# A change to a kernel

A Trainium2 kernel in Tile. Each change is traced through the code before it is run; then its result is given, and at the end why.

## The inputs

From the reference program:

~~~python
D_MODEL = 2048
BATCH = 1
SEQ = 256
DEPTH = 1
ATTN_WIDTH = D_MODEL // 2
ATTN_HEAD_DIM = 128
N_ATTN_HEADS = ATTN_WIDTH // ATTN_HEAD_DIM
SSM_WIDTH = D_MODEL - ATTN_WIDTH
SSM_HEAD_DIM = 64
N_SSM_HEADS = SSM_WIDTH // SSM_HEAD_DIM
N_SSM_GROUPS = 2
SSM_HEADS_PER_GROUP = N_SSM_HEADS // N_SSM_GROUPS
D_STATE = 128
SSM_CONV = 4
SSM_CHUNK = 256
SSM_CONV_CH = SSM_WIDTH + 2 * N_SSM_GROUPS * D_STATE
MOBA_BLOCK = 256
MOBA_TOPK = 3
MOBA_Q_CHUNK = 32
REL_BUCKETS = 32
REL_MAX_DIST = 128
FFN_DIM = 5632
FFN_CONV = 3
IN_COLS = 3 * ATTN_WIDTH + 2 * SSM_WIDTH + 2 * N_SSM_GROUPS * D_STATE + N_SSM_HEADS
EPS = 1e-6
GRID_W = 64
MEM_LEN = 256
NA_HEADS = 8
NA_HEAD_DIM = 128
NA_WIDTH = NA_HEADS * NA_HEAD_DIM
NA_ROWS_MAX = 8
NA_COLS = 16
MLA_HEADS = 8
MLA_Q_RANK = 512
MLA_KV_RANK = 256
MLA_NOPE_DIM = 128
MLA_ROPE_DIM = 64
MLA_V_DIM = 128
MLA_QK_DIM = MLA_NOPE_DIM + MLA_ROPE_DIM
MLA_WIDTH = MLA_HEADS * MLA_V_DIM
ROPE_THETA = 10000.0
Q_BLOCK = 128
X_HEADS = 4
def setup_inputs(seed=0):
    out = dict(first_inputs(seed))
    for name, value in second_inputs(seed + 1).items():
        if name != "x":
            out[name + "_2"] = value
    return out
def setup_inputs(seed=0):
    import zlib
    import numpy as np
    out = dict(_drawn_inputs(seed))
    spreads = {}
    factors = {'norm_mix_g': 2.761,
     'conv_ssm_b': 8.0,
     'd_skip': 4.111,
     'ssm_norm_g': 3.47,
     'norm_ffn_g': 3.278,
     'conv_ffn_b': 8.0,
     'ln_mix_2': 2.926,
     'q_norm_2': 8.0,
     'kv_norm_2': 4.916,
     'na_out_norm_2': 5.122,
     'mla_out_norm_2': 5.479,
     'ln_mem_2': 8.0,
     'mem_norm_2': 8.0,
     'ln_ffn_2': 5.037,
     'final_norm_2': 2.789}
    for name, (base, spread) in spreads.items():
        noise = np.random.default_rng([zlib.crc32(name.encode()), seed]).standard_normal(out[name].shape)
        drawn = base * np.exp(spread * noise) if base else spread * noise
        out[name] = __import__('jax').numpy.asarray(drawn.astype(out[name].dtype))
    for name, factor in factors.items():
        out[name] = (out[name] * factor).astype(out[name].dtype)
    return out
~~~

## The kernel

This version passes the check below. Parts that the changes do not touch are left out, as marked.

~~~python
from collections import defaultdict
from contextlib import ExitStack
import numpy as np
import concourse.bass as bass
import concourse.bacc as bacc
import concourse.tile as tile
from concourse import mybir
from concourse.bass_utils import run_bass_kernel_spmd
import concourse._compat as _compat
def _warn_once_fixed(msg, *args, **kwargs):
    kwargs.pop("level", None)
_compat.warn_once_per_call_stack = _warn_once_fixed
# ... lines 13 to 17 left out
F = mybir.dt.float32
R = mybir.dt.float32r
AF = mybir.ActivationFunctionType
OP = mybir.AluOpType
# ... lines 22 to 24 left out
T = 256
DM = 2048
# ... lines 27 to 31 left out
VECS = [
    ("mem_norm_2", 16), ("c", 16), ("norm_mix_g", 16), ("attn_norm_g", 8), ("conv_ssm_w", 48), ("conv_ssm_b", 12), ("ssm_norm_g", 8),
    ("norm_ffn_g", 16), ("conv_ffn_w", 264), ("conv_ffn_b", 88), ("final_norm_g", 16), ("ln_mix_2", 16),
    ("q_norm_2", 4), ("kv_norm_2", 2), ("na_out_norm_2", 8), ("mla_out_norm_2", 8), ("ln_mem_2", 16),
# ... lines 36 to 43 left out
KO_FT = [44, 40, 41, 42, 43] + list(range(24, 32))
IN1_KO = [(ft, kt) for kt in range(KT) for ft in KO_FT]
KH = KT // 2
SQ_TILES = [(ft, kt) for ft in range(16) for kt in range(KT)]
XK_TILES = [(ft, kt) for ks in (range(KH), range(KH, KT)) for ft in range(4) for kt in ks] + SQ_TILES[64:]
IN1_Z = [[(ft, kt) for ft in range(32, 40) for kt in ks] for ks in (range(KH), range(KH, KT))]
IN1_V = [[(half, kt) for half in range(2) for kt in ks] for ks in (range(KH), range(KH, KT))]
IN1_QK = [(ft, kt) for h in range(8) for ft in (h, 8 + h) for kt in range(KT)]
V_TILES = [(half, kt) for half in range(2) for kt in range(KT)]
X_TILES = [(half, kt) for half in range(4) for kt in range(KT)]
def out_tiles(lead, late, n_lead):
    t = [(ft, "b", kt) for ft in range(n_lead) for kt in lead]
    t += [(ft, "a", kt) for ft in range(n_lead) for kt in late]
    for ft in range(n_lead, 16):
        t += [(ft, "b", kt) for kt in lead] + [(ft, "a", kt) for kt in late]
    return t
OUT_TILES = out_tiles(range(8, 16), range(8), 4)
UP_TILES = [(ft, kt) for f in range(NF) for ft in (f, NF + f) for kt in range(KT)]
UP_KO = [(ft, kt) for kt in range(KT) for f in range(4) for ft in (f, NF + f)]
UP1_TILES = UP_KO + UP_TILES[len(UP_KO):]
DN_TILES = [(c, ft, kt) for c in range(NF // FC) for ft in range(16) for kt in range(c * FC, (c + 1) * FC)]
IN2_KV = [(ft, kt) for ft in (28, 29) for kt in range(KT)]
IN2_KR = [(30, kt) for kt in range(KT)]
IN2_CQ = [(ft, kt) for ft in range(24, 28) for kt in range(KT)]
IN2_QK = [(ft, kt) for h in range(8) for ft in (h, 8 + h) for kt in range(KT)]
UKV_V = [(0, 0), (0, 1), (1, 0), (1, 1)]
XO_TILES = ([(ft, kt) for ft in range(3) for kt in range(12)] + [(ft, kt) for ft in range(3) for kt in range(12, 16)]
            + [(ft, kt) for ft in range(3, 16) for kt in range(KT)])
def mla_tiles(p):
    t = [(("k", 2 * p + e), kt) for e in range(2) for kt in range(2)]
    t += [(("q", 2 * p + e), kt) for e in range(2) for kt in range(4)]
    t += [(("r", p), kt) for kt in range(4)]
    return t
def flip(t, n):
    return t.rearrange("p (b c) -> p b c", c=n)[:, :, ::-1]
class Unit:
    def __init__(self, src, width, steps):
        self.src, self.width, self.steps = src, width, steps
class Kern:
# ... lines 83 to 92 stand in the diff
    GF = 14
    PE0 = 4
    RL = 2
    ML = 4
    CS = 2
    DTD = 8
    XD = 9
    SG = 3
    SO = 9
    CBD = 6
    ND = 5
    AX = 58
    AE = 6
    def __init__(self, ctx, tc, d, out):
        self.tc, self.nc, self.d, self.out = tc, tc.nc, d, out
        e = ctx.enter_context
        self.cst = e(tc.tile_pool(name="cst", bufs=1))
        self.rawp = e(tc.tile_pool(name="rawp", bufs=self.RB))
        self.hip = e(tc.tile_pool(name="hip", bufs=self.HB))
        self.lop = e(tc.tile_pool(name="lop", bufs=self.HB))
        self.pgp = e(tc.tile_pool(name="pgp", bufs=self.NPG))
        self.hpp = e(tc.tile_pool(name="hpp", bufs=self.NHP))
        self.kpp = e(tc.tile_pool(name="kpp", bufs=7))
        self.stp = e(tc.tile_pool(name="stp", bufs=8))
        self.drp = e(tc.tile_pool(name="drp", bufs=1, space=DRAM))
        self.mmp = e(tc.tile_pool(name="mmp", bufs=4, space=PSUM))
        self.sp = e(tc.tile_pool(name="sp", bufs=2, space=PSUM))
        self.ptp = e(tc.tile_pool(name="ptp", bufs=1, space=PSUM))
        self.op = e(tc.tile_pool(name="op", bufs=1, space=PSUM))
        e(tc.manual_schedule())
        self.now = 0
# ... lines 124 to 129 stand in the diff
    def hp(self, name, shape=(128, 256), dt=F):
        return self.hpp.tile(list(shape), dt, name=name, tag="hp")
    def keep(self, name):
        return self.kpp.tile([128, T], F, name=name, tag="kp")
    def st(self, name, n=4):
        return self.stp.tile([128, 8], F, name=name, tag="st")[:, :n]
    def ps(self, pool, name):
        return {"mm": self.mmp, "S": self.sp, "PT": self.ptp, "O": self.op}[pool].tile([128, 512], F, name=name, tag=pool)
    def vec(self, name, i=0, n=1):
        o, _ = VOFF[name]
        return self.vecs[:, o + i:o + i + n]
    def later(self, delay, fn, *a):
        self.due[self.now + max(1, delay)].append((fn, a))
    def slot(self):
        self.now += 1
        for fn, a in self.due.pop(self.now, []):
            fn(*a)
    def flush(self):
        while self.due:
            self.slot()
    def run(self, stream, between):
        nc = self.nc
        raws, parts = {}, {}
        order, wait = [], []
        for i, u in enumerate(stream):
            if isinstance(u, Unit):
                n = (len(wait) + 1) // 2
                order += wait[:n] + [(i, 0)] + wait[n:] + [(i, 1)]
                wait = []
            elif u[0] == "ada":
# ... lines 160 to 168 stand in the diff
                    src = u.src if isinstance(u, Unit) else self.d["w_ada"][u[1]]
                    if st["dma"]:
                        nc.sync.dma_start(r, src)
                    else:
                        for p, (a, b) in enumerate(((0, 512), (512, 1024), (1024, DM))):
                            nc.sync.dma_start(r[:, a:b], src[:, a:b])
# ... lines 175 to 181 stand in the diff
        def split_next():
            i, h = order[st["split"]]
            u = stream[i]
            loads()
            if isinstance(u, Unit):
                r = raws[i][:, h * 1024:(h + 1) * 1024]
                hi = self.hip.tile([128, 1024], R, name="whi", tag="whi")
                lo = self.lop.tile([128, 1024], R, name="wlo", tag="wlo")
                self.nsub += 1
                eng = nc.gpsimd if self.pool_every and self.nsub % self.pool_every == 0 else nc.vector
                for a, b in (((0, 512), (512, 1024)) if self.nsub == 1 else ((0, 1024),)):
                    nc.scalar.activation(hi[:, a:b], r[:, a:b], AF.Copy)
                    eng.tensor_tensor(lo[:, a:b], r[:, a:b], hi[:, a:b].bitcast(F), op=OP.subtract)
# ... lines 195 to 201 stand in the diff
                r = raws[i][:, c]
                nc.vector.scalar_tensor_tensor(r, r, 1.0, self.sc[:, c], op0=OP.mult, op1=OP.mult,
# ... lines 204 to 210 stand in the diff
                    if u[2] is not None:
                        u[2]()
            elif not u[2]:
                u[1]()
            st["split"] += 1
            loads()
        nhalf = 0
        done = 0
        for i, u in enumerate(stream):
            if not isinstance(u, Unit):
                continue
            for h in range(2):
                while st["split"] < len(order) and done <= nhalf + self.LH:
                    if isinstance(stream[order[st["split"]][0]], Unit):
                        done += 1
                    split_next()
                nhalf += 1
                hi, lo = parts.pop((i, h))
                n = 1024 // u.width
                for s in range(n):
                    c = slice(s * u.width, (s + 1) * u.width)
                    u.steps[h * n + s](hi[:, c], lo[:, c])
                    if (s + 1) * u.width % 512 == 0:
                        self.slot()
    def _spans(self, keys):
        first, last = {}, {}
        for i, k in enumerate(keys):
            first.setdefault(k, i)
            last[k] = i
        return first, last
    def lin_b(self, src, tiles, act, evac, place=None, pair=False, pool=lambda b: "mm"):
        nc = self.nc
        keys = [t[:-1] for t in tiles]
        first, last = self._spans(keys)
        place = place or (lambda key: (key, 0))
        banks = {}
        def step(i):
            key, kt = keys[i], tiles[i][-1]
            def go(hi, lo):
# ... lines 250 to 255 left out
                nc.tensor.matmul(p, hi, a[:, 0], start=start, stop=False, skip_group_check=pair)
                nc.tensor.matmul(p, hi, a[:, 1], start=False, stop=False, skip_group_check=pair)
                nc.tensor.matmul(p, lo, a[:, 0], start=False, stop=(i == last[key]), skip_group_check=pair)
# ... lines 259 to 264 left out
        return [Unit(src[u], 128, [step(u * 16 + j) for j in range(16)]) for u in range(n)]
    def lin_a(self, src, tiles, act, evac):
# ... lines 267 to 270 left out
        def step(i):
            key, kt = tiles[i]
            def go(hi, lo):
# ... lines 274 to 276 left out
                for tb in range(2):
                    p = accs[key][tb]
                    c = slice(tb * 128, (tb + 1) * 128)
                    nc.tensor.matmul(p, a[:, 0, c], hi, start=(i == first[key]), stop=False)
                    nc.tensor.matmul(p, a[:, 0, c], lo, start=False, stop=False)
                    nc.tensor.matmul(p, a[:, 1, c], hi, start=False, stop=(i == last[key]))
                    if i == last[key]:
                        evac(key, tb, p)
            return go
        n = len(tiles) // 4
        return [Unit(src[u], 512, [step(u * 4 + j) for j in range(4)]) for u in range(n)]
    def mk_act(self, src, g=None, name="act"):
        nc = self.nc
        a = self.pg(name, (128, 2, T), R)
        if g is None:
            nc.scalar.activation(a[:, 0], src, AF.Copy)
            nc.vector.tensor_tensor(a[:, 1], src, a[:, 0].bitcast(F), op=OP.subtract)
        else:
            nc.scalar.activation(a[:, 0], src, AF.Copy, scale=g)
            nc.vector.scalar_tensor_tensor(a[:, 1], src, g, a[:, 0].bitcast(F), op0=OP.mult, op1=OP.subtract)
        return a
    def sq_add(self, sums, src, g=None, fresh=False, to=0, eng=None):
        nc = self.nc
        fresh = fresh or not sums
        t = self.hp("sq")
        if g is None:
            nc.scalar.activation(t, src, AF.Square)
        else:
            nc.scalar.activation(t, src, AF.Square, scale=g)
# ... lines 306 to 309 left out
    def ms_cols(self, accs):
        nc = self.nc
        p = self.ps("S", "ssum")
        for i, sums in enumerate(accs):
            for tb in range(2):
                for j, t in enumerate(sums):
                    nc.tensor.matmul(p[:, 2 * i + tb:2 * i + tb + 1], t[:, tb * 128:(tb + 1) * 128], self.ones[:, 0:1],
                                     start=(j == 0), stop=(j == len(sums) - 1))
        return p
    def power(self, out, src):
        self.nc.gpsimd.tensor_tensor(out, src, self.mhalf, op=OP.pow)
    def spread(self, c, name, pool=None):
        nc = self.nc
        p = self.ps("S", "rsb")
        for tb in range(2):
            nc.tensor.matmul(p[:, tb * 128:(tb + 1) * 128], c[:, tb:tb + 1].to_broadcast([128, 128]), self.ident,
                             start=True, stop=True)
        o = pool or self.hp(name)
        nc.scalar.activation(o, p[:, :T], AF.Copy)
        return o
    def norm(self, key, acc, width, wait=2, keep=False, then=None):
        nc = self.nc
        p = self.ms_cols([acc])
        c = self.cst.tile([128, 2], F, name="rc_" + key)
        nc.scalar.activation(c, p[:, :2], AF.Identity, scale=1.0 / width, bias=self.eps)
        self.power(c, c)
        self.rc[key] = c
        def second():
            self.rb[key] = self.spread(c, "rb_" + key, self.keep("rb_" + key) if keep else None)
            if then:
                then()
        if wait:
            self.later(wait, second)
        else:
            second()
    def soft(self, src, out, parts, sc=1.0):
        nc = self.nc
        m = self.st("stat", 8)
        for i, (a, b) in enumerate(parts):
            nc.vector.tensor_reduce(m[:, i:i + 1], src[:, a:b], axis=AX.X, op=OP.max, negate=True)
        mm = m[:, 0:2]
        if sc != 1.0:
            nc.vector.tensor_scalar(m[:, 2:4], m[:, 0:2], sc, None, op0=OP.mult)
            mm = m[:, 2:4]
        for i, (a, b) in enumerate(parts):
            nc.scalar.activation(out[:, a:b], src[:, a:b], AF.Exp, scale=sc, bias=mm[:, i:i + 1],
                                 accum_out=m[:, 4 + i:5 + i])
# ... lines 357 to 362 stand in the diff
        for kb in range(2):
# ... lines 364 to 375 stand in the diff
        self.consts = cst.tile([128, 704], F, name="consts")
        self.vecs = cst.tile([128, NVEC], F, name="vecs")
        self.mhalf = cst.tile([128, 2], F, name="mhalf")
        self.eps = cst.tile([128, 1], F, name="eps")
        self.x = cst.tile([128, KT, T], F, name="x")
        self.sc = cst.tile([128, DM], F, name="sc")
        self.adot = cst.tile([128, 192], F, name="adot")
        self.mod = cst.tile([128, 96], F, name="mod")
        self.ag = cst.tile([128, 32], F, name="ag")
        self.dtb = cst.tile([16, 1], F, name="dtb")
        self.al = cst.tile([128, 16], F, name="al")
        self.gg = cst.tile([128, 16], F, name="gg")
        self.ident = self.consts[:, 0:128]
        self.U = self.consts[:, 128:384]
        self.tri = self.U[:, 0:128]
        self.ones = self.U[:, 128:256]
        self.strict = self.consts[:, 384:512]
        self.perm = self.consts[:, 512:640]
        self.namask = self.consts[:, 640:704]
        zero = self.pg("zero")
        nc.vector.memset(zero, 0.0)
        warm = self.ps("mm", "warm")
        for _ in range(4):
            nc.tensor.matmul(warm, zero[:, :128], zero, start=True, stop=True)
        nc.vector.memset(self.mhalf, -0.5)
        nc.vector.memset(self.eps, EPS)
        nc.scalar.dma_start(self.vecs[:, 0:32], d["vecs"][:, 0:32])
        nc.scalar.dma_start(self.ident, d["consts"][:, 0:128])
        memt = [self.pg("memt", (128, 2, T)) for _ in range(8)]
        def load_mem(i):
            nc.sync.dma_start(memt[i], d["memT"][:, 2 * i:2 * i + 2])
        load_mem(0)
        load_mem(1)
        c = self.vec("c", 0, KT)
        nc.scalar.activation(c, c, AF.Silu)
        cb = [self.ps(pool, "cb") for pool in ("S", "S", "O", "PT")]
        for j in range(KT):
            nc.tensor.matmul(cb[j // 4][:, j % 4 * 128:j % 4 * 128 + 128], self.vec("c", j).to_broadcast([128, 128]),
                             self.ident, start=True, stop=True)
        def spread_c():
            for i in range(4):
                nc.scalar.activation(self.sc[:, i * 512:(i + 1) * 512], cb[i], AF.Copy)
# ... lines 418 to 420 left out
        def mem_acts(k0):
            for kt in range(k0, k0 + 8):
                macts[kt] = self.mk_act(memt[kt // 2][:, kt % 2], self.vec("mem_norm_2", kt))
        def mem_squares(q):
            for kt in range(4 * q, 4 * q + 4):
                self.sq_add(msum, memt[kt // 2][:, kt % 2], fresh=kt < 2, to=kt % 2, eng=(nc.gpsimd, nc.vector)[kt % 2])
            if q == 3:
                self.later(4, lambda: self.norm("mem", msum, DM, wait=2, keep=True))
# ... lines 429 to 440 left out
        def square_x(q):
            for ft in range(4 * q, 4 * q + 4):
                self.sq_add(xs, self.x[:, ft])
            if q == 3:
                self.later(8, lambda: self.norm("x", xs, DM, wait=2, keep=True))
# ... lines 446 to 460 left out
        stream = []
# ... lines 462 to 464 left out
        for i, u in enumerate(head):
            need = 0 if i < 32 else 2 * KH if i < 40 else min(32, 2 * ((16 * (i - 40) + 15) // 13 + 1))
            while ada and n - len(ada) < max(need, pace(i)):
                stream.append(ada.pop(0))
            stream.append(u)
            if i == 1:
                stream += [("do", lambda i=i: load_mem(i), True) for i in range(4, 8)] + [("do", lambda: mem_acts(8), False)]
            if i in (1, 2, 3):
                stream += [("do", lambda q=q: mem_squares(q), False) for q in ((0,), (1, 2), (3,))[i - 1]]
            if i == 3:
                stream.append(("do", load_consts, True))
            if 4 <= i < 8:
                stream.append(("do", lambda q=i - 4: load_x(q), True))
            if 6 <= i < 10:
                stream.append(("do", lambda q=i - 6: square_x(q), False))
            for at, every in ((50, 1), (53 + self.PY, self.PE1)):
                if i == at:
                    stream.append(("do", lambda e=every: setattr(self, "pool_every", e), False))
        assert not ada
        stream.append(("do", lambda: setattr(self, "pool_every", self.PE2), False))
        ffn = self.ffn1()
        late = sum(pairs[16 - self.ND:], [])
        for i, u in enumerate(ffn):
            if i == 8 + self.PX:
                stream.append(("do", lambda: setattr(self, "pool_every", 0), False))
            while late and i >= 7 - len(late) * 7 / (2 * self.ND):
                stream.append(late.pop(0))
            stream.append(u)
            if last and i >= self.GF and i % 2 == 1:
                stream.append(last.pop(0))
        stream += self.mixer2()
        stream += self.xattn()
        stream += self.ffn2()
# ... lines 498 to 501 left out
        self.run(stream, between)
# ... lines 503 to 509 left out
    def ada_norm(self, ft, which, acts, norm):
        nc = self.nc
        assert (which, ft) in self.modulated
        rs = self.rb[norm]
        o = 48 * which + ft
        t = self.hp("nx")
# ... lines 516 to 518 left out
        a = self.pg("act", (128, 2, T), R)
        nc.scalar.activation(a[:, 0], t, AF.Identity, bias=shift)
        nc.vector.scalar_tensor_tensor(a[:, 1], t, shift, a[:, 0].bitcast(F), op0=OP.add, op1=OP.subtract)
        acts[ft] = a
    def mem_units(self, macts):
        nc, d = self.nc, self.d
        self.kx = self.drp.tile([16, 128, T], F, name="kx")
        self.vx = self.drp.tile([4, 128, 2, 512], F, name="vx")
# ... lines 527 to 529 left out
        def store_k(ft, p):
            if ft % 2 == 0:
                kxs[ft // 2] = self.pg("kxs", (128, 2, T))
            t = kxs[ft // 2]
            nc.vector.tensor_tensor(t[:, ft % 2], p[:, :T], self.rb["mem"], op=OP.mult)
            if ft % 2:
                nc.gpsimd.dma_start(self.kx[ft - 1:ft + 1].rearrange("f p t -> p f t"), t)
        def ev_v(half, tb, p):
            t = self.pg("vxs")
            nc.scalar.activation(t, p, AF.Copy, scale=self.rc["mem"][:, tb:tb + 1])
            nc.gpsimd.dma_start(self.vx[half, :, tb], t)
        act = lambda kt: macts[kt]
        return self.lin_b(d["w_xk"], XK_TILES, act, ev_k, pool=lambda b: {4: "O", 5: "PT"}.get(b[0], "mm")) + self.lin_a(d["w_xv"], X_TILES, act, ev_v)
    def rel_load(self):
        nc, d = self.nc, self.d
        self.relb = self.cst.tile([33, 8], F, name="rb")
        self.oh = self.pg("oh")
# ... lines 547 to 549 left out
    def rel_bias(self):
# ... lines 551 to 553 left out
        t = self.pg("relv")
        nc.scalar.activation(t[:8, :384], p[:8, :384], AF.Copy)
        self.rv = self.drp.tile([8, 384], F, name="rv")
        nc.gpsimd.dma_start(self.rv, t[:8, :384])
    def mixer1(self):
# ... lines 559 to 563 left out
        def conv(i, p, t):
            w = lambda j: self.vec("conv_ssm_w", 12 * j + i)
            nc.scalar.activation(t, p[:, :T], AF.Identity, scale=w(3), bias=self.vec("conv_ssm_b", i))
# ... lines 567 to 569 left out
        def half_page(store, key, j, name):
            if j % 2 == 0:
                store[key, j // 2] = self.pg(name, (128, 2, T))
            return store[key, j // 2][:, j % 2]
        ko = {}
        def ev_ko(ft, bank):
# ... lines 576 to 579 left out
            ko[ft] = self.pg("ko")
            nc.scalar.activation(ko[ft], bank, AF.Copy)
            for f in (ft - 1, ft):
                self.later(2 + self.CS * (KO_FT.index(f) - 1), conv_ko, f, ko[ft][:, (f % 2) * T:(f % 2) * T + T])
        def conv_ko(f, src):
            if f < 40:
                conv(f - 24, src, half_page(xc, "x", f - 24, "xc"))
            elif f < 42:
                conv(f - 32, src, half_page(xbc, "b", f - 40, "xb"))
            else:
                conv(f - 32, src, half_page(xbc, "c", f - 42, "xcc"))
# ... lines 591 to 594 left out
        def cb(g):
# ... lines 596 to 599 left out
            CB[g] = self.pg("cbm")
            nc.vector.tensor_tensor(CB[g][:, :T], p[:, :T], self.U, op=OP.mult)
            nc.vector.tensor_tensor(CB[g][:, T:384], p[:, T:384], self.tri, op=OP.mult)
        def ev_dt(ft, p):
            t = self.hp("dtT")
            nc.scalar.activation(t[:16], p[:16, :T], AF.Identity, bias=self.dtb)
            self.later(self.DTD, dt_nat, t)
        def dt_nat(t):
            p = self.ps("PT", "dtp")
            for tb in range(2):
                nc.tensor.transpose(p[:, tb * 16:tb * 16 + 16], t[:16, tb * 128:(tb + 1) * 128], self.ident[:16, :16])
            w = self.hp("dtw")
            v = w.rearrange("p (a b) -> p a b", b=32)
            x, u, s, s2, y, ea = (v[:, i] for i in range(6))
            A = self.cst.tile([128, 32], F, name="A")
            D = self.cst.tile([128, 32], F, name="dtn")
            nc.vector.tensor_copy(x, p[:, :32])
            nc.scalar.activation(u, x, AF.Abs)
            nc.scalar.activation(u, u, AF.Exp, scale=-1.0)
# ... lines 619 to 628 left out
            for tb in range(2):
                nc.vector.scalar_tensor_tensor(A[:, tb * 16:tb * 16 + 16], D[:, tb * 16:tb * 16 + 16], -1.0, ea[:, :16],
# ... lines 631 to 639 left out
        def x_nat(ft):
            p = self.ps("PT", "xT")
            for tb in range(2):
                nc.tensor.transpose(p[:, tb * 128:(tb + 1) * 128], xc["x", ft // 2][:, ft % 2, tb * 128:(tb + 1) * 128],
                                    self.ident)
            o = half_page(X, "X", ft, "xn").rearrange("p (b h e) -> p b h e", b=2, h=2)
            pv = p[:, :T].rearrange("p (b h e) -> p b h e", b=2, h=2)
            for tb in range(2):
                nc.vector.tensor_tensor(o[:, tb], pv[:, tb], dt["D"][:, tb, 2 * ft:2 * ft + 2, None].to_broadcast([128, 2, 64]),
                                        op=OP.mult)
        def ev_z0(ft, p):
            nc.scalar.activation(half_page(z, "z", ft - 32, "zs"), p[:, :T], AF.Copy)
# ... lines 652 to 664 left out
        def seg_m(h):
            G["M", h] = M = self.hp("segM", (128, 2, 128))
            for tb in range(2):
                nc.scalar.activation(M[:, tb], self.strict, AF.Copy, scale=dt["A"][:, tb, h:h + 1])
        def seg(h):
            A, M = dt["A"], G.pop(("M", h))
# ... lines 671 to 674 left out
            G[h] = self.pg("G")
# ... lines 676 to 680 left out
        def y_pair(ft):
            p = self.ps("O", "y")
            x = X["X", ft // 2][:, ft % 2].rearrange("p (b c) -> p b c", b=2)
            for e in range(2):
                o, c, g = p[64 * e:64 * e + 64, :T], slice(64 * e, 64 * e + 64), G.pop(2 * ft + e)
# ... lines 686 to 702 left out
        def group_acts(gi):
            rs = self.rb["ssm%d" % gi]
# ... lines 705 to 709 left out
        def ssm_act(ft, zt):
            sacts[8 + ft] = self.mk_act(zt, self.vec("ssm_norm_g", ft))
        V, q = {}, {}
        def ev_v0(half, tb, p):
            V[tb, half] = self.pg("v")
            nc.scalar.activation(V[tb, half], p, AF.Copy)
        def ev_v(half, tb, p):
            nc.vector.tensor_tensor(V[tb, half], p, V[tb, half], op=OP.add)
        def ev_qk(ft, p):
            t = self.hp("qk")
            if ft < 8:
                nc.scalar.activation(flip(t, 128), p[:, :T].rearrange("p (b c) -> p b c", c=128), AF.Copy, scale=128 ** -0.5)
            else:
                nc.scalar.activation(t, p[:, :T], AF.Copy)
# ... lines 724 to 728 left out
        def load_bias(h):
            q["b", h] = b = self.hp("relb")
            rv = self.rv
            nc.gpsimd.dma_start(b, bass.AP(tensor=rv.tensor, offset=rv.offset + h * 384, ap=[[1, 128], [1, T]]))
        def scores(h):
            qt, kt_, b = q.pop(h), q.pop(8 + h), q.pop(("b", h))
# ... lines 735 to 737 left out
            P = self.pg("P")
# ... lines 739 to 742 left out
        def trans(h, P):
# ... lines 744 to 746 left out
            o = self.pg("ptS")
            nc.scalar.activation(flip(o[:, :384], 128), p[:, :384].rearrange("p (b c) -> p b c", c=128), AF.Copy)
            self.later(2 if h == 7 else 3, pv, h, o)
        asum = []
        def pv(h, o):
            p = self.ps("O", "o")
            c = slice((h % 4) * 128, (h % 4) * 128 + 128)
            nc.tensor.matmul(p[:, :T], V[0, h // 4][:, c], o[:, :T], start=True, stop=False)
            nc.tensor.matmul(p[:, 128:T], V[1, h // 4][:, c], o[:, T:384], start=False, stop=True)
            self.sq_add(asum, p[:, :T], fresh=h == 7)
            sacts[h] = self.mk_act(p[:, :T], self.vec("attn_norm_g", h))
# ... lines 758 to 765 left out
        def ev_out(key, bank):
# ... lines 767 to 769 left out
            t = self.hp("mixt")
            x = self.x[:, ft]
            nc.vector.tensor_tensor(t, bank[:, T:512], self.rb["attn"], op=OP.mult)
# ... lines 773 to 776 left out
            else:
                self.sq_add(xsum, x, fresh=True)
                self.xa2 = {}
                self.norm("ffn", xsum, DM, wait=0)
# ... lines 781 to 788 left out
    def ffn1(self):
        nc, d = self.nc, self.d
        gt, tmp = {}, {}
        def ev_up(ft, p):
            t = self.hp("up")
            w = lambda j: self.vec("conv_ffn_w", 88 * j + ft)
            nc.scalar.activation(t, p[:, :T], AF.Identity, scale=w(2), bias=self.vec("conv_ffn_b", ft))
# ... lines 796 to 798 left out
        def gate(ft, t):
# ... lines 800 to 802 left out
            else:
                nc.vector.tensor_tensor(t, t, tmp.pop(ft - NF), op=OP.mult)
                self.later(1, product, ft - NF, t)
        def product(f, t):
            gt[f] = self.mk_act(t)
        def ev_ko(ft, bank):
            if ft < NF:
                return "keep"
            t = self.pg("ko")
            nc.scalar.activation(t, bank, AF.Copy)
# ... lines 813 to 825 left out
        def squares(ft, x):
            self.sq_add(self.s12[0], x, fresh=ft == 15)
            self.sq_add(self.s12[1], x, self.vec("final_norm_g", ft), fresh=ft == 15)
            self.xa3[ft] = self.mk_act(x, self.gg[:, ft:ft + 1])
# ... lines 830 to 839 left out
    def two_norms(self):
        nc = self.nc
        p = self.ms_cols([self.s12[0], self.s12[1]])
        c = self.cst.tile([128, 8], F, name="rc_two")
        nc.scalar.activation(c[:, 0:2], p[:, 0:2], AF.Identity, scale=1.0 / DM, bias=self.eps)
        self.power(c[:, 0:2], c[:, 0:2])
        nc.vector.scalar_tensor_tensor(c[:, 2:4], p[:, 2:4], 1.0 / DM, c[:, 0:2], op0=OP.mult, op1=OP.mult)
# ... lines 847 to 850 left out
        self.rs12c = c[:, 4:6]
# ... lines 852 to 855 left out
    def mixer2(self):
# ... lines 857 to 859 left out
        st = {}
        kva, cqa = {}, {}
        sums = defaultdict(list)
        def ev_kv(ft, p):
            i = ft - 28
            t = self.hp("ckv")
            nc.vector.tensor_tensor(t, p[:, :T], self.rs12, op=OP.mult)
            kva[i] = self.mk_act(t, self.vec("kv_norm_2", i))
            self.sq_add(sums["kv"], t, fresh=True)
            if i == 1:
                self.later(3, kv_norm)
        def kv_norm():
            self.norm("kv", sums["kv"], 256, keep=True)
            for ft in range(KT):
                self.later(8 + ft, x_b, ft)
        def x_b(ft):
            x = self.x[:, ft]
            nc.vector.scalar_tensor_tensor(x, x, self.vec("final_norm_g", ft), self.rsf, op0=OP.mult, op1=OP.mult)
        def rope(src, dst):
            p = self.ps("O", "sw")
            nc.tensor.matmul(p[:, :T], self.perm, src, start=True, stop=True)
            t = self.hp("sw")
            nc.vector.tensor_tensor(t, p[:, :T], st["sin"], op=OP.mult)
            nc.vector.tensor_tensor(dst, src, st["cos"], op=OP.mult)
            nc.vector.tensor_tensor(dst, dst, t, op=OP.add)
        def ev_kr(ft, p):
            cs = self.pg("cossin", (128, 2, T))
            nc.gpsimd.dma_start(cs, d["cossin"])
            st["cos"], st["sin"] = cs[:, 0], cs[:, 1]
            t = self.hp("kr0")
            nc.vector.tensor_tensor(t, p[:, :T], self.rs12, op=OP.mult)
            st["kr"] = self.keep("kr")
            self.later(2, rope, t, st["kr"])
        def ev_cq(ft, p):
            i = ft - 24
            t = self.hp("cq")
            nc.vector.tensor_tensor(t, p[:, :T], self.rs12, op=OP.mult)
            cqa[i] = self.mk_act(t, self.vec("q_norm_2", i))
            self.sq_add(sums["cq"], t, fresh=i == 3)
            if i == 3:
                self.later(3, lambda: self.norm("q", sums["cq"], 512, keep=True))
# ... lines 901 to 921 stand in the diff
            if st["n", who] == 8:
                self.later(1, out_norm, who)
        def out_norm(who):
            self.norm(who, sums[who], 1024, wait=1, keep=True)
        def ev_pair(key, p):
            what, h = key
            t = self.hp("mla" + what)
            nc.vector.tensor_tensor(t, p[:, :T], self.rb["kv" if what == "k" else "q"], op=OP.mult)
            q["m" + what, h] = t
            if what == "r":
                self.later(self.RL, rope, t, t2 := self.hp("qr"))
                q["qr", h] = t2
                for e in range(2):
                    self.later(self.ML + 3 * e, mla_scores, 2 * h + e)
        def mla_scores(h):
            k_, q_, qr = q.pop(("mk", h)), q.pop(("mq", h)), q["qr", h // 2]
            q.pop(("mr", h // 2), None)
            e = h % 2
            s = slice(64 * e, 64 * e + 64)
            p = self.ps("S", "s")
            for qb in range(2):
                c = slice(qb * 128, qb * 128 + 128)
                o = p[:, qb * T:(qb + 1) * T]
                nc.tensor.matmul(o, q_[:, c], k_, start=True, stop=False)
                nc.tensor.matmul(o, qr[s, c], st["kr"][s, :], start=False, stop=True)
            P = self.pg("P")
            self.soft(p, P, [(0, T), (T, 2 * T)], sc=192 ** -0.5)
            self.later(4, trans, h, P, Vm, 8 + h, "mla_out_norm_2", "mlas")
        def ev_qk(ft, p):
            t = self.hp("qk")
            if ft < 8:
                nc.vector.scalar_tensor_tensor(flip(t, 64), p[:, :T].rearrange("p (b c) -> p b c", c=64), 128 ** -0.5,
                                               self.rs12.rearrange("p (b c) -> p b c", c=64), op0=OP.mult, op1=OP.mult)
            else:
                nc.vector.tensor_tensor(t, p[:, :T], self.rs12, op=OP.mult)
            q["n", ft] = t
            if ft < 7:
                load_bias(ft + 1)
            if ft >= 8:
                self.later(2, na_scores, ft - 8)
        def load_bias(h):
            q["nb", h] = b = self.pg("nab", (128, 2, 4, 64))
# ... lines 964 to 972 left out
        def na_scores(h):
            q_, k_, b = q.pop(("n", h)), q.pop(("n", 8 + h)), q.pop(("nb", h))
            p = self.ps("S", "s")
            for qb in range(2):
                nc.tensor.matmul(p[:, qb * T:(qb + 1) * T], q_[:, qb * 128:qb * 128 + 128], k_, start=True, stop=True)
# ... lines 978 to 980 left out
            self.later(4, trans, h, P, V, h, "na_out_norm_2", "nas", 64)
# ... lines 982 to 985 left out
        qk = self.lin_b(W[15:31], IN2_QK, act, ev_qk)
        pairs = []
        for p in range(4):
            kinds = mla_tiles(p)
            tiles = [(k[0], k[1], (k[0], kt)) for k, kt in kinds]
            pairs += self.lin_b(d["w_mla"][1 + p:2 + p], tiles, lambda w: (kva if w[0] == "k" else cqa)[w[1]], ev_pair)
        for p in range(4):
            units += [pairs[p]] + qk[2 * p:2 * p + 2]
        units += qk[8:]
        self.s3 = []
        self.xa4 = {}
        def ev_out(key, bank):
            ft, grp = key
            if grp == "b":
                return "keep"
            x = self.x[:, ft]
            t, u = self.hp("mixt"), self.hp("mixu")
            nc.vector.tensor_tensor(t, bank[:, 0:T], self.rb["mlas"], op=OP.mult)
            nc.vector.tensor_tensor(u, bank[:, T:], self.rb["nas"], op=OP.mult)
            nc.vector.tensor_tensor(t, t, u, op=OP.add)
            nc.vector.tensor_tensor(x, x, t, op=OP.add)
            self.next_act(ft, self.s3, self.xa4, "ln_mem_2")
        units += self.lin_b(d["w_out_2"], OUT_TILES, lambda kt: oacts[kt], ev_out,
                            place=lambda key: (key[0], 0 if key[1] == "b" else T))
        return units
    def next_act(self, ft, s, acts, g):
        x = self.x[:, ft]
        last = ft == 15
        def go():
            self.sq_add(s, x, fresh=last)
            acts[ft] = self.mk_act(x, self.vec(g, ft))
        if last:
            go()
            self.later(2, lambda: self.norm(g, s, DM, wait=1, keep=True))
        else:
            self.later(2, go)
    def xattn(self):
        nc, d = self.nc, self.d
# ... lines 1024 to 1049 stand in the diff
        def trans(h, P):
            o = self.p_t(P)
            for i in range(2):
                self.later(2 + i, pv, h, o, i)
        def pv(h, o, i):
# ... lines 1055 to 1063 stand in the diff
        def ev_o(ft, p):
            x = self.x[:, ft]
            nc.vector.tensor_tensor(x, p[:, :T], x, op=OP.add)
            self.next_act(ft, self.s4, self.xa5, "ln_ffn_2")
        return (self.lin_b(d["w_xq"], SQ_TILES, lambda kt: self.xa4[kt], ev_q)
                + self.lin_b(d["w_xo"], XO_TILES, lambda kt: oacts[kt], ev_o))
    def ffn2(self):
        nc, d = self.nc, self.d
        gt, tmp = {}, {}
        def ev_up(ft, p):
            t = self.hp("up")
            nc.vector.tensor_tensor(t, p[:, :T], self.rb["ln_ffn_2"], op=OP.mult)
            self.later(2, gate, ft, t)
        def gate(ft, t):
            if ft < NF:
                nc.scalar.activation(t, t, AF.Silu)
                tmp[ft] = t
            else:
                nc.vector.tensor_tensor(t, t, tmp.pop(ft - NF), op=OP.mult)
                self.later(1, product, ft - NF, t)
        def product(f, t):
            gt[f] = self.mk_act(t)
        fs = []
        def ev_dn(key, p):
            c, ft = key
            x = self.x[:, ft]
            nc.vector.tensor_tensor(x, p[:, :T], x, op=OP.add)
            if c == NF // FC - 1:
                self.sq_add(fs, x, fresh=ft == 15)
                nc.scalar.activation(x, x, AF.Copy, scale=self.vec("final_norm_2", ft))
                if ft == 15:
                    self.norm("fin", fs, DM, wait=0)
                    rs = self.rb["fin"]
                    for a, b, eng in ((0, 1, nc.vector), (1, 3, nc.vector), (12, 16, nc.gpsimd), (3, 6, nc.vector), (6, 9, nc.vector),
                                      (9, 12, nc.vector)):
                        y = self.x[:, a:b]
                        eng.tensor_tensor(y, y, rs[:, None, :].to_broadcast([128, b - a, T]), op=OP.mult)
                        nc.sync.dma_start(self.out[:, a:b], y)
        up = self.lin_b(d["w_gu"], UP_TILES, lambda kt: self.xa5[kt], ev_up)
# ... lines 1103 to 1110 left out
    kt = np.array([t[-1] for t in tiles])
# ... lines 1112 to 1117 left out
    kt = np.array([t[1] for t in tiles])
# ... lines 1119 to 1149 left out
def _layout(a):
# ... lines 1151 to 1155 left out
    o["w_ada"] = np.ascontiguousarray(a["w_ada"][0].T).reshape(96, 128, DM)
# ... lines 1157 to 1168 left out
    parts = {"k": wk, "q": uq[:, :, :128], "r": np.ascontiguousarray(uq[:, :, 128:]).reshape(512, 4, 128)}
    mla = [_units_a(wv, UKV_V)]
    for p in range(4):
        blocks = [parts[k[0]][kt * 128:(kt + 1) * 128, k[1]] for k, kt in mla_tiles(p)]
# ... lines 1173 to 1195 left out
def kernel(**inputs):
    arrays = _layout({k: np.asarray(v) for k, v in inputs.items()})
    nc = bacc.Bacc("TRN2", target_bir_lowering=False, num_devices=1)
    d = {k: nc.dram_tensor("in_" + k, v.shape, F, kind="ExternalInput").ap() for k, v in arrays.items()}
    out = nc.dram_tensor("out", (128, KT, T), F, kind="ExternalOutput").ap()
# ... lines 1201 to 1205 left out
    return np.ascontiguousarray(y.transpose(1, 0, 2).reshape(DM, T).T)[None]
~~~

## The check

Each version is built for the chip and then run in the instruction-level simulator with its race detector on. The run must end, and the outputs must be finite and agree with the reference within bounds. A version can fail by a data race, a semaphore race, a deadlock, NaN or inf, wrong values, a read of memory that it has not written, or a refusal by the build. The simulator fills memory that was never written with NaN and refuses most reads of bytes that still belong to an earlier tile. Tile gives a tile its slot at its first write; tiles of one tag take their slots in the order in which the code first writes them, while other ready work may be reordered; a deadlock over slots is found when the kernel is built.

## Change 1, to the kernel above

~~~diff
--- before.py
+++ after.py
@@ -83,10 +83,11 @@
     LH = 3
     HB = 4
     RB = 5
-    NPG = 39
+    NPG = 43
     NHP = 10
     AR = 0.64
     PE1 = 2
+    XK = 4
     PY = 6
     PE2 = 1
     PX = 0
@@ -124,6 +125,7 @@
         self.due = defaultdict(list)
         self.rc, self.rb = {}, {}
         self.modulated = set()
+        self.live = 0
         self.nsub, self.pool_every = 0, self.PE0
     def pg(self, name, shape=(128, 512), dt=F):
         return self.pgp.tile(list(shape), dt, name=name, tag="pg")
@@ -160,9 +162,9 @@
                 wait += [(i, 0), (i, 1)]
             else:
                 order.append((i, 0))
-        st = {"dma": 0, "split": 0, "live": 0}
+        st = {"dma": 0, "split": 0}
         def loads():
-            while st["dma"] < len(stream) and st["live"] < self.RB:
+            while st["dma"] < len(stream) and self.live < self.RB:
                 u = stream[st["dma"]]
                 if not (isinstance(u, tuple) and u[0] == "do"):
                     r = self.rawp.tile([128, DM], F, name="raw", tag="raw")
@@ -175,7 +177,7 @@
                             if p == 0:
                                 between()
                     raws[st["dma"]] = r
-                    st["live"] += 1
+                    self.live += 1
                 elif u[2]:
                     u[1]()
                 st["dma"] += 1
@@ -195,7 +197,7 @@
                 parts[i, h] = (hi, lo)
                 if h == 1:
                     del raws[i]
-                    st["live"] -= 1
+                    self.live -= 1
             elif u[0] == "ada":
                 j = u[1]
                 c = slice(h * 1024, (h + 1) * 1024)
@@ -204,7 +206,7 @@
                                                accum_out=self.adot[:, 2 * j + h:2 * j + h + 1])
                 if h == 1:
                     del raws[i]
-                    st["live"] -= 1
+                    self.live -= 1
                     nc.vector.scalar_tensor_tensor(self.mod[:, j:j + 1], self.adot[:, 2 * j:2 * j + 1],
                                                    self.adot[:, 2 * j + 1:2 * j + 2], self.vec("b_ada", j),
                                                    op0=OP.add, op1=OP.add)
@@ -357,6 +359,19 @@
         nc.vector.reciprocal(m[:, 6:8], m[:, 4:6])
         for i, (a, b) in enumerate(parts):
             nc.vector.tensor_scalar(out[:, a:b], out[:, a:b], m[:, 6 + i:7 + i], None, op0=OP.mult)
+    def parts(self, src, name, scale=None, turned=0):
+        nc = self.nc
+        hi, lo = self.pg(name, dt=R), self.pg(name, dt=R)
+        h, l = hi, lo
+        if turned:
+            h, l, src = flip(hi, turned), flip(lo, turned), src.rearrange("p (b c) -> p b c", c=turned)
+        if scale is None:
+            nc.scalar.activation(h, src, AF.Copy)
+            nc.vector.tensor_tensor(l, src, h.bitcast(F), op=OP.subtract)
+        else:
+            nc.scalar.activation(h, src, AF.Copy, scale=scale)
+            nc.vector.scalar_tensor_tensor(l, src, scale, h.bitcast(F), op0=OP.mult, op1=OP.subtract)
+        return hi, lo
     def p_t(self, P, turned=0):
         nc = self.nc
         p = self.ps("PT", "pt")
@@ -364,12 +379,12 @@
             for qb in range(2):
                 nc.tensor.transpose(p[:, kb * T + qb * 128:kb * T + qb * 128 + 128],
                                     P[:, qb * T + kb * 128:qb * T + kb * 128 + 128], self.ident)
-        o = self.pg("ptS")
-        if turned:
-            nc.scalar.activation(flip(o, turned), p.rearrange("p (b c) -> p b c", c=turned), AF.Copy)
-        else:
-            nc.scalar.activation(o, p, AF.Copy)
-        return o
+        return self.parts(p, "ptS", turned=turned)
+    def mm3(self, o, a, b, start, stop):
+        nc = self.nc
+        nc.tensor.matmul(o, a[0], b[0], start=start, stop=False)
+        nc.tensor.matmul(o, a[0], b[1], start=False, stop=False)
+        nc.tensor.matmul(o, a[1], b[0], start=False, stop=stop)
     def build(self):
         nc, d = self.nc, self.d
         cst = self.cst
@@ -901,21 +916,20 @@
         V, Vm, q = {}, {}, {}
         oacts = {}
         def ev_v(half, tb, p):
-            V[tb, half] = self.pg("vna")
-            nc.scalar.activation(V[tb, half], p, AF.Copy, scale=self.rs12c[:, tb:tb + 1])
+            V[tb, half] = self.parts(p, "vna", self.rs12c[:, tb:tb + 1])
         def ev_vm(half, tb, p):
             if half == 1 and tb == 0:
                 load_bias(0)
-            Vm[tb, half] = self.pg("vmla")
-            nc.scalar.activation(Vm[tb, half], p, AF.Copy, scale=self.rc["kv"][:, tb:tb + 1])
+            Vm[tb, half] = self.parts(p, "vmla", self.rc["kv"][:, tb:tb + 1])
         def trans(h, P, V_, kt, g, who, turned=0):
             o = self.p_t(P, turned)
             self.later(2, pv, h, o, V_, kt, g, who)
         def pv(h, o, V_, kt, g, who):
             p = self.ps("O", "o")
             c = slice((h % 4) * 128, (h % 4) * 128 + 128)
-            nc.tensor.matmul(p[:, :T], V_[0, h // 4][:, c], o[:, :T], start=True, stop=False)
-            nc.tensor.matmul(p[:, :T], V_[1, h // 4][:, c], o[:, T:], start=False, stop=True)
+            for tb in range(2):
+                self.mm3(p[:, :T], [x[:, c] for x in V_[tb, h // 4]], [x[:, tb * T:(tb + 1) * T] for x in o],
+                         start=(tb == 0), stop=(tb == 1))
             st["n", who] = st.get(("n", who), 0) + 1
             self.sq_add(sums[who], p[:, :T], fresh=st["n", who] == 8)
             oacts[kt] = self.mk_act(p[:, :T], self.vec(g, h))
@@ -1024,26 +1038,39 @@
         q, kv, oacts = {}, {}, {}
         def ev_q(ft, p):
             h, j = divmod(ft, 4)
-            if j % 2 == 0:
-                q[h, j // 2] = self.pg("xq", (128, 2, T))
-            nc.vector.tensor_tensor(q[h, j // 2][:, j % 2], p[:, :T], self.rb["ln_mem_2"], op=OP.mult)
+            t = self.hp("xq")
+            nc.vector.tensor_tensor(t, p[:, :T], self.rb["ln_mem_2"], op=OP.mult)
+            split_q(h, j, t)
             if j == 0:
                 load(h)
+            if j == 2:
+                self.later(self.XK, split_k, h)
             if j == 3:
                 self.later(2, scores, h)
+                self.later(4, split_v, h)
+        def split_q(h, j, t):
+            q[h, j] = self.mk_act(t)
         def load(h):
-            for i in range(2):
-                kv["k", h, i] = self.pg("kxl", (128, 2, T))
-                nc.gpsimd.dma_start(kv["k", h, i], self.kx[4 * h + 2 * i:4 * h + 2 * i + 2].rearrange("f p t -> p f t"))
-            for tb in range(2):
-                kv["v", h, tb] = self.pg("vxl")
-                nc.gpsimd.dma_start(kv["v", h, tb], self.vx[h, :, tb])
+            kv[h] = r = self.rawp.tile([128, DM], F, name="kv", tag="raw")
+            self.live += 1
+            nc.gpsimd.dma_start(r[:, :1024].rearrange("p (f t) -> p f t", t=T), self.kx[4 * h:4 * h + 4].rearrange("f p t -> p f t"))
+            nc.gpsimd.dma_start(r[:, 1024:].rearrange("p (b c) -> p b c", b=2), self.vx[h])
+        def split_k(h):
+            kv["k", h] = [self.parts(kv[h][:, 512 * i:512 * i + 512], "xk") for i in range(2)]
+        def split_v(h):
+            r = kv.pop(h)
+            kv["v", h] = [self.parts(r[:, 1024 + 512 * i:1536 + 512 * i], "xv") for i in range(2)]
+            self.live -= 1
         def scores(h):
             p = self.ps("S", "s")
+            k = kv.pop(("k", h))
             for qb in range(2):
+                o = p[:, qb * T:(qb + 1) * T]
+                c = slice(qb * 128, qb * 128 + 128)
                 for j in range(4):
-                    nc.tensor.matmul(p[:, qb * T:(qb + 1) * T], q[h, j // 2][:, j % 2, qb * 128:qb * 128 + 128],
-                                     kv["k", h, j // 2][:, j % 2], start=(j == 0), stop=(j == 3))
+                    a = q[h, j]
+                    self.mm3(o, (a[:, 0, c], a[:, 1, c]), [x[:, j % 2 * T:j % 2 * T + T] for x in k[j // 2]],
+                             start=(j == 0), stop=(j == 3))
             P = self.pg("P")
             self.soft(p, P, [(0, T), (T, 2 * T)], sc=512 ** -0.5)
             self.later(5, trans, h, P)
@@ -1055,9 +1082,10 @@
             p = self.ps("O" if i == 0 else "PT", "o")
             for j in range(2):
                 c = slice((2 * i + j) * 128, (2 * i + j) * 128 + 128)
+                u = p[:, j * T:(j + 1) * T]
                 for tb in range(2):
-                    nc.tensor.matmul(p[:, j * T:(j + 1) * T], kv["v", h, tb][:, c], o[:, tb * T:(tb + 1) * T],
-                                     start=(tb == 0), stop=(tb == 1))
+                    self.mm3(u, [x[:, c] for x in kv["v", h][tb]], [x[:, tb * T:(tb + 1) * T] for x in o],
+                             start=(tb == 0), stop=(tb == 1))
             for j in range(2):
                 oacts[4 * h + 2 * i + j] = self.mk_act(p[:, j * T:(j + 1) * T])
         self.s4, self.xa5 = [], {}
~~~

### Trace

1. Hunks in order.
- Constants: `NPG` 39→43 (slots of tag "pg", 2 KiB each); new `XK = 4`.
- `self.live` replaces `st["live"]`, counting "raw" slots against `RB = 5`.
- New method `parts`: two "pg" pages (hi, lo) where one page stood before.
- `p_t` now returns such a pair (tag "pg"); new `mm3` issues three matmuls.
- mixer2: `V` and `Vm` become pairs, and `pv` uses `mm3`.
- xattn: q pages through `mk_act`; k and v loaded into one "raw" tile, then split by `split_k` and `split_v`; `scores` and `pv` use `mm3`.

2. Does the larger pool fit? In bytes: raw 5×8192=40960; whi and wlo 2×16384=32768; pg 43×2048=88064; hp 10240; kp 7168; st 256. That is 179456. Against 224−16 KiB, about 208 KiB, roughly 33,400 bytes remain. The printed `cst` tiles without `vecs` take 28896 (x 16384, sc 8192, consts 2816, adot 768, mod 384, the small ones 352). Printed VECS entries total 562 columns, and `b_ada`, `ln_ffn_2` and `final_norm_2` are used too, about 690, so 2760 bytes. The `rc_` tiles, `A`, `dtn` and `rb` add about 740. Roughly 1 KiB is left. Some VECS lines are left out, so the total cannot be closed exactly; nothing printed overflows.

3. New operands. `parts` writes hi by ScalarE and lo by VectorE, with `src` in PSUM and `h` in SBUF: one PSUM tensor input, which the Trainium skill's PSUM page permits on VectorE. The outputs of `mm3` are at most 256 columns of one bank. Group flags: the first call has start true and its two followers false; the later `tb` call has start false and ends with stop. One group is open at a time in each bank, closing before the next column range starts. Legal as printed.

4. xattn raw tile. A `lin_b` unit has 16 tiles and makes four `slot()` calls. With evacuation on the last tile, ev_q(j=0) of head h is at 16h, j=2 at 16h+8, `split_k` at 16h+12, `scores` at 16h+14, `split_v` at 16h+16, and `pv` at 16h+21 and 16h+22. Each name is written before it is read. At `load(0)`, `live` is 5 and becomes 6, so the kv DMA waits for a raw slot. The oldest raw has its second half split at the start of the next half, on ScalarE and VectorE (`pool_every` was set to 0 in ffn1), not behind the gpsimd DMA. For later heads `split_v` at 16h+16 lowers the count just before `load(h+1)`. `kx[4h:4h+4]` is four rows of 256 (1024 columns); `vx[h]` is 2×512. That question closes at the `nc.vector` choice in `split_next`.

5. xattn pages, at most: xa4 16, oacts of three heads 12, q 4, k 4, then P 1: 37 at head 3. Below 43.

6. mixer2 pages: do the doubled `V`, `Vm` and `ptS` fit? `V[tb, half]` has four keys, so 8 pages instead of 4; `Vm` likewise 8. Pages held at the start of the pair loop: xa3 16 (`self.xa3[ft] = self.mk_act(...)`, used by the q/k units up to the last; the `act` line is left out), V 8, Vm 8, kva 2, cqa 4, cossin 1, nab(0) 1 from `load_bias(0)` in `ev_vm`. Total 40. The old code had 32.

7. First trip, p=0, counting slots from the start of `pairs[0]`. Key "r" evacuates at 3; `self.ML + 3 * e` puts `mla_scores` at 7 and 10, `trans` four later at 11 and 14, and `pv` at 13 and 16. `qk[0]` evacuates at 7 and calls `load_bias(1)`; `qk[1]` evacuates at 11, giving `na_scores(0)` at 13.
- Slot 7: P of head 0, 41; nab(1), 42.
- Slot 10: P of head 1, 43. The pool is full.
- Slot 11: `trans(0)` transposes P of head 0, which then frees it (42); ptS hi takes it to 43; ptS lo asks for the 44th.

8. Can anything free a page for that lo? The lo write is a VectorE op reading the "PT" bank, and "PT" has `bufs=1`.
- ptS hi and lo are freed by `pv(0)` at slot 13, which needs the lo itself.
- P of head 1 is freed by the transposes at slot 14. They follow `pv(0)` on TensorE, and they need the PT bank that the blocked lo still reads.
- nab(0) is held at least until `na_scores(0)`, whose k operand is evacuated on VectorE by `ev_qk` after the blocked op; `na_scores` is also queued after `pv(0)` at slot 13.
- Vm half 0 needs `pv` of head 3; kva and cqa need pair 3; xa3 needs the last qk unit. All come later.
So lo waits for a page whose release waits for lo: a cycle.

9. Does the count hold against the passing code's constant? Old, p=1, slot 23: held 31 (xa3 16, V 4, Vm 4, kva 2, cqa 4, cossin 1), oacts 3, nab 2, P 1, ptS 1 = 38. Old, p=2, slot 35: Vm half 0 gone (29), oacts 6, nab 2, P 1, ptS 1 = 39. That equals the old `NPG = 39` exactly, so the timing model agrees with the tuned constant.

10. Middle trips for the new code, in case reordered work slips past p=0: p=1, slot 23: 39+3+2+1+2 = 47. p=2, slot 35: 35+6+2+1+2 = 46. With 43 slots the shortage is three or four pages, and one nab page released early would not cover it. The last trip, p=3, falls as kva and cqa go. The change adds eight long-lived pages plus one for ptS, yet only four slots.

11. Weighing. Values, names and operand rules hold on the printed lines. The raw accounting closes, and the SBUF total appears to fit narrowly. The fault met first is the "pg" exhaustion in mixer2's first pair, a slot cycle rather than a shortage of SBUF, and one the build would find. Remaining doubt is in the left-out lines of `lin_b` and of the mixer2 unit list, which could shift a page or two. Forecast: deadlock.

Verdict before the run: it deadlocks (chance of passing: 7 in 100).

### Result

The version deadlocked.

~~~text
DeadlockException: Deadlock detected!
Tile raw_16576 (needed by I-16577, InstDMACopy from kernel.py::173) is waiting for a slot of tag 'raw' (without tag= or offset=, a tile's tag is its name) of pool 'rawp' (bufs=5); all of that tag's slots are held by raw_16227, raw_16269, raw_16328, raw_16403, raw_16490.
Tile ptS_16554 (needed by I-16556, InstTensorTensor from kernel.py::370) is waiting for a slot of tag 'pg' of pool 'pgp' (bufs=43); all of that tag's slots are held by P_16522, act_14099, act_14180, act_14279, act_14364, act_14463, act_14544, act_14641, act_14728, act_14825, act_14906, act_15005, act_15090, act_15189, act_15270, act_15367, act_15433, act_15524, act_15590, act_15739, act_15807, act_15878, act_15949, cossin_15662, nab_16308, nab_16481, ptS_16553, vmla_16282, vmla_16283, vmla_16289, vmla_16290, vmla_16313, vmla_16314, vmla_16320, vmla_16321, vna_16108, vna_16109, vna_16115, vna_1 [cut]
If the tiles on a line above must be live at the same time, raise bufs= for their tag or give some of them another tag.
  line 1229, in kernel: with tile.TileContext(nc) as tc:
~~~

## Trying a fix

Steps 6 to 8 found this. The message's ptS_16554, wanted at line 370, is their lo page; the 43 holders show one P, 22 act, two nab, cossin, ptS_16553 and eight vmla. The cut vna list must hold eight. raw_16576 waits downstream. Splitting V and Vm per head in `pv` supplies the room.

~~~diff
--- before.py
+++ after.py
@@ -917,9 +917,11 @@
         oacts = {}
         def ev_v(half, tb, p):
-            V[tb, half] = self.parts(p, "vna", self.rs12c[:, tb:tb + 1])
+            V[tb, half] = self.pg("vna")
+            nc.scalar.activation(V[tb, half], p, AF.Copy, scale=self.rs12c[:, tb:tb + 1])
         def ev_vm(half, tb, p):
             if half == 1 and tb == 0:
                 load_bias(0)
-            Vm[tb, half] = self.parts(p, "vmla", self.rc["kv"][:, tb:tb + 1])
+            Vm[tb, half] = self.pg("vmla")
+            nc.scalar.activation(Vm[tb, half], p, AF.Copy, scale=self.rc["kv"][:, tb:tb + 1])
         def trans(h, P, V_, kt, g, who, turned=0):
             o = self.p_t(P, turned)
@@ -928,6 +930,10 @@
             p = self.ps("O", "o")
             c = slice((h % 4) * 128, (h % 4) * 128 + 128)
+            v = self.pg("vs", (128, 2, T), R)
             for tb in range(2):
-                self.mm3(p[:, :T], [x[:, c] for x in V_[tb, h // 4]], [x[:, tb * T:(tb + 1) * T] for x in o],
+                src, w = V_[tb, h // 4][:, c], slice(tb * 128, tb * 128 + 128)
+                nc.scalar.activation(v[:, 0, w], src, AF.Copy)
+                nc.vector.tensor_tensor(v[:, 1, w], src, v[:, 0, w].bitcast(F), op=OP.subtract)
+                self.mm3(p[:, :T], (v[:, 0, w], v[:, 1, w]), [x[:, tb * T:(tb + 1) * T] for x in o],
                          start=(tb == 0), stop=(tb == 1))
             st["n", who] = st.get(("n", who), 0) + 1
~~~

Eight long-lived pages go and one short page per `pv` comes, so step 9's peak of 39 becomes 39 plus ptS lo plus `vs`, 41 of 43. The three products remain, with V still split exactly from fp32. No pool grows. Risks are the narrow SBUF total of step 2 and a second fault in xattn, whose raw tile and pages this build had not reached; its page count there stays near 37. Chance of passing: 80 in 100.

The patched version passed the check.

The pass confirms that 43 pages suffice once `V` and `Vm` stay single, and that xattn and the space total hold. The patched version was not run on a chip, and the 41 itself was not measured. The patch cures the fault: all three products remain, and each head's columns are still split into a hi and a lo part. The source of that split is now the scaled value stored in fp32, no longer the PSUM value scaled again for the lo; the pass shows values within the bounds, not that the split is exact. The split now stands in `pv`, directly before the products that wait for it. The hunks were not tested singly.

## Why change 1 failed

The deciding rule is in the message: a tile waits until a slot of its tag is released, and here that release stood behind the waiting tile itself. Before the change, one page per value tile and one for `p_t` kept the peak of step 9 at the old `NPG = 39`. The raw line is likely a consequence: splits that free raw stand behind the blocked lo on VectorE.

On a chip. The build stops while the instructions are being ordered, so no program exists and nothing reaches a chip.

The trace in hindsight. Steps 6 to 8 decided it, and the holder list, as far as it is printed, agrees with their counts. Step 6 rested on the left-out `act` line for the life of xa3, and step 8 on the left-out use of nab; step 8 also does not list cossin and the V pages, whose last readers come later too. The peaks 47 and 46 of step 10 were not run, since the build stopped at the first pair. Step 2's doubt over space is settled by the patched version, which keeps `NPG = 43` and builds. The xattn reasoning of steps 4 and 5 is consistent with that pass.

To carry over. When a change turns one pool tile into a hi and lo pair, count the live pages of that tag at each point of the loop, long-lived holders first, and check whether the reader that frees a page needs the tile still waiting.
